# A change to a kernel

A Trainium2 kernel in raw Bass. Each change is traced through the code before it is run; then its result is given, and at the end why.

## The inputs

From the reference program:

~~~python
D_MODEL = 1024
BATCH = 1
SEQ = 512
DEPTH = 2
GRID_W = 64
CTX_LEN = 256
ROPE_BASE = 10000.0
ALPHA = (2 * DEPTH) ** 0.25
BETA = (8 * DEPTH) ** -0.25
N_EVEN = (DEPTH + 1) // 2
N_ODD = DEPTH // 2
Q_BLOCK = 128
EPS = 1e-5
NEG = -1e30
H_MLA = 8
MLA_NOPE = 64
MLA_ROPE = 32
MLA_V = 64
MLA_Q_LORA = 384
MLA_KV_LORA = 256
H_RET = 4
RET_DK = 128
RET_DV = 128
RET_CHUNK = 128
AB_IN = MLA_Q_LORA + MLA_KV_LORA + MLA_ROPE + 2 * H_RET * RET_DK + 2 * H_RET * RET_DV
AB_MIX = H_MLA * MLA_V + H_RET * RET_DV
H_M = 8
M_DK = 64
M_DV = 128
M_CHUNK = 64
CONV_W = 3
M_IN = 2 * H_M * M_DK + 2 * H_M * M_DV + 4 * H_M
M_MIX = H_M * M_DV
D_FF = -(-8 * D_MODEL // (3 * 256)) * 256
kernel_name = 'hybrid_mla_retention_mlstm_dit'
_drawn_inputs = setup_inputs
def setup_inputs(seed: int = 0) -> dict:
    key = jax.random.key(seed)
    ks = jax.random.split(key, 24)
    f32 = jnp.float32
    D = D_MODEL
    def nrm(k, shape, s):
        return s * jax.random.normal(k, shape, f32)
    ret_base = jnp.log1p(-(2.0 ** (-5.0 - jnp.arange(H_RET, dtype=f32))))
    f_lin = jnp.linspace(3.0, 6.0, H_M, dtype=f32)
    zeros_h = jnp.zeros((H_M,), f32)
    gate_base = jnp.stack([zeros_h, f_lin, zeros_h, f_lin])
    return {
        'x': nrm(ks[0], (BATCH, SEQ, D), 1.0),
        'c': nrm(ks[1], (BATCH, D), 1.0),
        'ctx': nrm(ks[2], (BATCH, CTX_LEN, D), 1.0),
        'c_ctx': nrm(ks[3], (D,), 1.0),
        'mod_w': nrm(ks[4], (DEPTH, D, 6 * D), 0.5 * D ** -0.5),
        'mod_b': nrm(ks[5], (DEPTH, 6 * D), 0.02),
        'ln_g': 1.0 + nrm(ks[6], (DEPTH, 2, D), 0.02),
        'ln_b': nrm(ks[7], (DEPTH, 2, D), 0.02),
        'ffn_w_in': nrm(ks[8], (DEPTH, D, 2 * D_FF), D ** -0.5),
        'ffn_w_out': nrm(ks[9], (DEPTH, D_FF, D), BETA * D_FF ** -0.5),
        'ab_w_in': nrm(ks[10], (N_EVEN, D, AB_IN), D ** -0.5),
        'mla_q_norm': 1.0 + nrm(ks[11], (N_EVEN, MLA_Q_LORA), 0.02),
        'mla_w_uq': nrm(ks[12], (N_EVEN, MLA_Q_LORA, H_MLA * (MLA_NOPE + MLA_ROPE)), MLA_Q_LORA ** -0.5),
        'mla_kv_norm': 1.0 + nrm(ks[13], (N_EVEN, MLA_KV_LORA), 0.02),
        'mla_w_ukv': nrm(ks[14], (N_EVEN, MLA_KV_LORA, H_MLA * (MLA_NOPE + MLA_V)), MLA_KV_LORA ** -0.5),
        'ret_log_decay': ret_base * (1.0 + nrm(ks[15], (N_EVEN, 2, H_RET), 0.05)),
        'ab_w_out': nrm(ks[16], (N_EVEN, AB_MIX, D), BETA * AB_MIX ** -0.5),
        'm_w_in': nrm(ks[17], (N_ODD, D, M_IN), D ** -0.5),
        'm_conv_w': nrm(ks[18], (N_ODD, CONV_W, 2 * H_M * M_DK), CONV_W ** -0.5),
        'm_conv_b': nrm(ks[19], (N_ODD, 2 * H_M * M_DK), 0.02),
        'm_gate_b': gate_base[None] + nrm(ks[20], (N_ODD, 4, H_M), 0.1),
        'm_norm_g': 1.0 + nrm(ks[21], (N_ODD, M_MIX), 0.02),
        'm_w_out': nrm(ks[22], (N_ODD, M_MIX, D), BETA * M_MIX ** -0.5),
    }
def setup_inputs(seed=0):
    import zlib
    import numpy as np
    out = dict(_drawn_inputs(seed))
    spreads = {}
    factors = {'ctx': 3.534,
     'c_ctx': 2.898,
     'mod_b': 4.931,
     'mla_q_norm': 8.0,
     'mla_w_uq': 8.0,
     'mla_kv_norm': 8.0,
     'mla_w_ukv': 3.29,
     'ret_log_decay': 3.245,
     'm_conv_b': 8.0,
     'm_norm_g': 8.0}
    for name, (base, spread) in spreads.items():
        noise = np.random.default_rng([zlib.crc32(name.encode()), seed]).standard_normal(out[name].shape)
        drawn = base * np.exp(spread * noise) if base else spread * noise
        out[name] = __import__('jax').numpy.asarray(drawn.astype(out[name].dtype))
    for name, factor in factors.items():
        out[name] = (out[name] * factor).astype(out[name].dtype)
    return out
~~~

## The kernel

This version passes the check below. Parts that the changes do not touch are left out, as marked.

~~~python
from contextlib import ExitStack
import numpy as np
import concourse.bass as bass
from concourse import mybir
F32 = mybir.dt.float32
F32R = mybir.dt.float32r
ALU = mybir.AluOpType
ACT = mybir.ActivationFunctionType
AX = mybir.AxisListType
P = 128
D = 1024
KD = D // P
LAT, CTX = 512, 256
T = LAT + CTX
TT = T // P
LT = LAT // P
# ... lines 17 to 21 left out
H_MLA, NOPE, ROPE, MLA_V = 8, 64, 32, 64
DQ = NOPE + ROPE
Q_LORA, KV_LORA = 384, 256
KQ, KKV = Q_LORA // P, KV_LORA // P
H_RET, RET_D = 4, 128
H_M, M_DK, M_DV = 8, 64, 128
D_FF = -(-8 * D // (3 * 256)) * 256
FC = D_FF // P
THIRDS = ((0, 8), (8, 8), (16, FC - 16))
RING = 4
UNIT = 1024
C_KR = Q_LORA + KV_LORA
C_RQ = C_KR + ROPE
C_RK = C_RQ + H_RET * RET_D
C_RV = C_RK + H_RET * RET_D
C_RG = C_RV + H_RET * RET_D
C_MK = H_M * M_DK
C_MV = 2 * H_M * M_DK
C_MO = C_MV + H_M * M_DV
C_MG = C_MO + H_M * M_DV
V_C, V_CC, V_LG, V_LB = 0, 8, 16, 48
V_QN, V_KVN, V_CW, V_CB, V_NG = 80, 83, 85, 109, 117
V_ROWS = 125
REL_W = 896
# ... lines 46 to 87 left out
def build(nc, x, c, ctx, c_ctx, mod_w, mod_b, ln_g, ln_b, ffn_w_in, ffn_w_out, ab_w_in, mla_q_norm, mla_w_uq,
# ... lines 89 to 91 left out
    def sb(name, shape, dt=F32, at=None):
        return (at or es).enter_context(nc.sbuf_tensor(name, shape, dt))
    def under(*specs):
        st = ExitStack()
        r = [sb(name, shape, dt, at=st) for name, shape, dt in specs]
        st.close()
        return r if len(r) > 1 else r[0]
# ... lines 99 to 105 left out
    ring = sb("ring", [P, RING, UNIT])
# ... lines 107 to 117 left out
    _, nx, whi1 = under(("nx_pad", [P, 2 * LAT], F32), ("nx", [P, 2, LAT], F32R), ("whi1", [P, 2, UNIT], F32R))
# ... lines 119 to 123 left out
    ph = phase()
# ... lines 125 to 146 left out
    sb("wsp_in0_rest", [P, 4 * UNIT - TT * H_RET * RET_D], at=m0)
    cosM = sb("cosM", [P, 2, LAT], at=m0)
    ph = phase()
# ... lines 150 to 165 left out
    ph = phase()
    _, wsp_out0 = under(("wsp_out0_pad", [P, 320], F32), ("wsp_out0", [P, 2, 2, UNIT], F32R))
# ... lines 168 to 171 left out
    Q_ROPE, Q_NOPE, KV_NOPE, KV_V = 0, H_MLA * ROPE, 0, H_MLA * NOPE
# ... lines 173 to 180 left out
    m1 = phase()
    oT_a, hb = under(("oT_a", [P, KD // 2, LAT], F32R), ("hb", [P, LT, D], F32))
    _, oT_c = under(("oT_c_pad", [P, KD // 2 * LAT], F32), ("oT_c", [P, 2, LAT], F32R))
    hT1 = sb("hT1", [P, KD, T], F32R, at=m1)
    hlo_out1 = under(("hlo_out1", [P, KD, LAT], F32R))
    mq = sb("mq", [P, H_M // 2, LAT], at=m1)
    mk = sb("mk", [P, H_M // 2, T], at=m1)
    wgr, wgf, wg, selr = under(("wgr", [P, KD, 4 * H_M], F32), ("wgf", [P, KD, P], F32), ("wg", [P, 2, KD, P], F32R),
                               ("selr", [P, SEL_W], F32))
    mv = sb("mv", [P, TT, H_M, M_DV + 1], at=m1)
    hlo1 = under(("hlo1", [P, KD, T], F32R))
    hlo1_raw = under(("hlo1_raw", [P, KD, T], F32))
    mo = sb("mo", [P, LT, H_M * M_DV], at=m1)
    qs = sb("qs", [P, 2, 2, LAT], at=m1)
    acol = sb("acol", [P, 2, LT, H_M], at=m1)
    wcol = sb("wcol", [P, 2, TT, H_M], at=m1)
    fcol = sb("fcol", [P, 2, LT, H_M], at=m1)
    negm = lnbuf[:, :, :].rearrange("p a t -> p (a t)")[:, 0:2 * LAT].rearrange("p (d t) -> p d t", d=2)
    ph = phase()
    wlo1 = sb("wlo1", [P, 2, UNIT], F32R, at=ph)
    gb = sb("gb", [P, 1], at=ph)
    qr = under(("qr", [P, 2, LAT], F32))
    cpad = sb("cpad", [P, 2, T + 4], at=ph)
    cacc = sb("cacc", [P, 2, T + 2], at=ph)
    li = sb("li", [P, 2, T], at=ph)
    lf = sb("lf", [P, 2, T], at=ph)
# ... lines 207 to 226 stand in the diff
    hhi = sb("hhi", [P, KD, T], F32R, at=ph)
    hlo_raw = under(("hlo_raw", [P, KD, T], F32))
    hlo = sb("hlo", [P, KD, T], F32R, at=ph)
    ZW = T + 4
    uhi, ulo = under(("uhi", [P, 8, T], F32R), ("ulo", [P, 8, T], F32R))
    zhi, zlo = sb("zhi", [P, KD, ZW], F32R, at=ph), sb("zlo", [P, KD, ZW], F32R, at=ph)
    wsplit = sb("wsplit", [P, RING, 2, UNIT], F32R, at=ph)
# ... lines 234 to 237 left out
    def w_part(s, part):
        return wsplit[:, (s + 2) % RING, part, :]
    def hidden(third, j):
        return (u0[:, 0, :], u0[:, 1, :]) if third == 0 and j == 0 else (uhi[:, j, :], ulo[:, j, :])
    ph = phase()
# ... lines 243 to 252 left out
    PS = [es.enter_context(nc.psum_tensor(f"ps{i}", [P, 1024], F32)) for i in range(4)]
    def half(i):
        return PS[i // 2][:, 512 * (i % 2):512 * (i % 2) + 512]
    def fin_bank(t, q):
        return half(2 * t + 1 - q)
    N_IN0, N_OUT, N_FFN, N_IN1 = 22, KD, sum(2 * nj + KD for _, nj in THIRDS), 24
    STAGES = (("mod00", KD), ("mod01", KD), ("in0", N_IN0), ("mod03", KD), ("mod04", KD), ("mod02", KD), ("mod10", KD),
              ("mod11", KD), ("mod05", KD), ("mod14", KD), ("mod15", KD), ("out0", N_OUT), ("ffn0", N_FFN), ("mod12", KD), ("mod13", KD), ("in1", N_IN1),
              ("out1", N_OUT), ("ffn1", N_FFN))
    NB = {}
    UB = {}
# ... lines 264 to 266 left out
    for stage, count in STAGES:
        NB[stage], UB[stage], SB[stage] = len(freed_by), u, v
# ... lines 269 to 277 left out
    for stage, _ in STAGES:
# ... lines 279 to 294 left out
    def view(slot, k):
        return ring[:, slot, :].rearrange("p (k n) -> p k n", k=k)
    landed = [sem(f"landed{i}") for i in range(RING)]
    consts_in, tabs_in, x_in, wq_in, wkv_in, gate_in = (sem(s) for s in ("consts_in", "tabs_in", "x_in", "wq_in", "wkv_in", "gate_in"))
    unit_done = sem("unit_done")
# ... lines 300 to 316 left out
    gate_mm, gate_ev, f_ev, conv_done, silu_ev, vg_ev, pad_ok = (sem(s) for s in ("gate_mm", "gate_ev", "f_ev", "conv_done", "silu_ev", "vg_ev", "pad_ok"))
    ls_in, ls_ln, rows_ok, floor_in, floor_ok, tr_mm, tr_ev = (sem(s) for s in ("ls_in", "ls_ln", "rows_ok", "floor_in", "floor_ok", "tr_mm", "tr_ev"))
    row_zero, nx_hi, nx_lo, wr_in, wr_exp, qr_in, qx_hi, qx_lo, sel_ok = (sem(s) for s in ("row_zero", "nx_hi", "nx_lo", "wr_in", "wr_exp", "qr_in", "qx_hi", "qx_lo", "sel_ok"))
    m_kt, m_kw, m_mb, mexp, msel, m_qb, m_q, m_s, m_p, m_u, m_st = (sem(s) for s in ("m_kt", "m_kw", "m_mb", "mexp", "msel", "m_qb", "m_q", "m_s", "m_p", "m_u", "m_st"))
    m_o, m_num, mvar, mrstd, mn_done = (sem(s) for s in ("m_o", "m_num", "mvar", "mrstd", "mn_done"))
# ... lines 322 to 327 left out
    NF = len(F_COLS)
# ... lines 329 to 343 left out
    M_SCALE, R_SCALE, A_SCALE = M_DK ** -0.5, RET_D ** -0.5, DQ ** -0.5
# ... lines 345 to 367 left out
    NORM_ENDS = (2, 4, 6, 8)
# ... lines 369 to 371 left out
    def _(sp):
        def unit(n, dst, src):
            sp.dma_start(dst, src).then_inc(landed[n % RING], 16)
        def slot_free(n):
            if n >= RING:
                direct, i = freed_by[n - RING]
                sp.wait_ge(unit_done if direct else lo_made, i + 1)
# ... lines 379 to 385 left out
        w_in = ab_w_in[0].rearrange("(k p) n -> p k n", p=P)
        for f, c0 in enumerate(F_COLS):
            n, w = NB["in0"] + f, P
            if c0 == C_KR:
                c0, w = C_KR - NOPE, DQ
# ... lines 391 to 403 left out
        for i in range(8):
            n, c0 = NB["in0"] + NF + i, (C_RV, C_RG)[i // 4]
# ... lines 406 to 408 left out
        sp.wait_ge(unit_done, UB["in0"] + N_IN0)
# ... lines 410 to 419 left out
        for m in range(KD):
            n = NB["out0"] + m
            slot_free(n)
            unit(n, view(n % RING, KD), w_out[:, :, m * P:(m + 1) * P])
        def ffn_units(l):
# ... lines 425 to 428 left out
            for third, (j0, nj) in enumerate(THIRDS):
                start = 0
                if third == 0:
                    for s in range(4):
                        slot_free(first + s)
                        c0 = (j0 + s // 2) * P + (s % 2) * D_FF
                        n = (first + s) % RING
                        unit(n, view(n, KD), w_up[:, :, c0:c0 + P])
                    start = 1
                with sp.Fori(start, nj // 2) as it:
                    for s in range(4):
                        sp.wait_ge(lo_made, it * 4 + (U + s - RING + 1))
                        n = (first + s) % RING
                        unit(n, view(n, KD), w_up[:, :, bass.ds(it * (2 * P) + ((j0 + s // 2) * P + (s % 2) * D_FF), P)])
                U += 2 * nj
                with sp.Fori(0, 2) as it:
                    for s in range(4):
                        sp.wait_ge(lo_made, it * 4 + (U + s - RING + 1))
                        n = (first + s) % RING
                        dst = ring[:, n, 0:nj * P].rearrange("p (k n) -> p k n", k=nj)
                        unit(n, dst, w_dn[:, j0:j0 + nj, bass.ds(it * (4 * P) + s * P, P)])
# ... lines 450 to 453 left out
        w_in = m_w_in[0].rearrange("(k p) n -> p k n", p=P)
        for i in range(N_IN1):
            n = NB["in1"] + i
# ... lines 457 to 467 stand in the diff
            slot_free(n)
            unit(n, view(n % RING, KD), w_out[:, :, m * P:(m + 1) * P])
        ffn_units(1)
        made = {"d": 0, "p": 0}
        for by, t, q in FIN_OUT:
            made[by] += 1
            sp.wait_ge(fin_dve if by == "d" else fin_pool, made[by])
            cols = slice(512 * q, 512 * (q + 1))
            sp.dma_start(out[0, t * P:(t + 1) * P, cols], orow[:, t, cols]).then_inc(out_st, 16)
        sp.wait_ge(out_st, 16 * len(FIN_OUT))
    @block.tensor
    def _(pe):
        pe.sem_inc(ffn_tile, TILE_CREDIT)
        def loaded(n):
            pe.wait_ge(landed[n % RING], 16 * (n // RING + 1))
# ... lines 483 to 486 left out
        def mod_rows(l, g, pair, first=0, end=KD):
            for k in range(first, end):
                n = NB[f"mod{l}{g}"] + k
                loaded(n)
                for b in range(4):
                    mm = pe.matmul(pair[32 * b:32 * b + 2, 256 * b:256 * (b + 1)], s_kv[:, k, :], ring[:, n % RING, 256 * b:256 * (b + 1)],
                                   start=(k == 0), stop=(k == KD - 1))
                mm.then_inc(unit_done, 1)
        def mod_rows_stacked(l, g, bank, first=0, end=KD):
            for k in range(first, end):
                n = NB[f"mod{l}{g}"] + k
                loaded(n)
                for b in range(4):
                    mm = pe.matmul(bank[32 * b:32 * b + 2, 0:256], s_kv[:, k, :], ring[:, n % RING, 256 * b:256 * (b + 1)],
                                   start=(k == 0), stop=(k == KD - 1))
                mm.then_inc(unit_done, 1)
# ... lines 503 to 526 left out
        def three(dst, hi_lo_pairs, first, last):
            (s_hi, m_hi), (s_lo, m_lo) = hi_lo_pairs
            pe.matmul(dst, s_hi, m_hi, start=first, stop=False)
            pe.matmul(dst, s_hi, m_lo, start=False, stop=False)
            return pe.matmul(dst, s_lo, m_hi, start=False, stop=last)
        def split_unit(stage, i):
            pe.wait_ge(lo_made, SB[stage] + i + 1)
# ... lines 534 to 551 left out
        def feature_chunk(f, ks):
            hi = DQ if f == 5 else P
            split_unit("in0", f)
# ... lines 555 to 559 left out
            if k == KD - 1:
                mm.then_inc(unit_done, 1)
        for f in range(NF):
# ... lines 563 to 570 left out
            elif f >= 2:
# ... lines 572 to 582 left out
                pe.wait_ge(ip_ev, 6)
                pe.wait_ge(tabs_in, 16 * 4)
                rotate(0, half(6), rot_mla, rot_source(5), NOPE, DQ, rope_mm, rope_ev)
# ... lines 586 to 592 stand in the diff
                for k in (2 * q, 2 * q + 1):
                    w_hi, w_lo = (wsp[a][:, i % 2, 512 * (k % 2):512 * (k % 2) + 512] for a in range(2))
                    for t, b in banks:
                        if k == 0:
                            ready(b)
# ... lines 598 to 603 stand in the diff
        rotate(8, half(6), rot_ret, rot_source(13), 0, P, rope_mm, rope_ev)
        def rg_ready_for(b):
            if b < 4:
# ... lines 607 to 609 left out
        token_major("in0", NF + 4, [(0, 0), (1, 1), (2, 2), (3, 3), (4, 6), (5, 7)], *in0_parts, rg_ready_for)
        def ret_scores(h):
            pe.wait_ge(rope_done, 6 + h)
            for i, (j, seg) in enumerate(RET_TILES):
# ... lines 614 to 638 left out
        mod_rows(0, 3, PS[2], 0, RING)
        ret_scores(0)
        mod_rows(0, 3, PS[2], RING, KD)
# ... lines 642 to 655 left out
        for m, (kind, i) in enumerate(MLA):
# ... lines 657 to 671 left out
            else:
                nk, k0 = (KKV, KQ) if kind == "k_nope" else (KQ, 0)
                for k in range(nk):
                    w, c0 = {"q_rope": (wuq, Q_ROPE), "q_nope": (wuq, Q_NOPE), "k_nope": (wukv, KV_NOPE)}[kind]
# ... lines 676 to 747 left out
                    mod_columns(*ATT_MODS[q], half(7))
        def turn_chunk(l, c, source):
            for t in range(NT[l] // P):
                mm = pe.transpose(oT_bank(l, c)[:, t * P:(t + 1) * P], source(c, t), ident)
            mm.then_inc(oT_mm, 1)
        def m_source(c, t):
            return mo[:, t, c * P:(c + 1) * P]
        def out_projection(l, source, h_lo, wsp):
            for c in (rg_chunks(0) if l == 0 else range(4, KD)):
                if l == 1 and c == 4:
                    pe.wait_ge(m_num, LT * NP)
                if l == 1 and c % 2 == 0:
                    pe.wait_ge(mn_done, c // 2 + 1)
# ... lines 761 to 763 left out
            for m in range(KD):
# ... lines 765 to 768 left out
                split_unit(f"out{l}", m)
                for k in range(KD):
                    if m == 0:
                        pe.wait_ge(oT_ev, KD * l + k + 1)
                    w_hi, w_lo = (wsp[:, a, m % 2, k * P:(k + 1) * P] for a in range(2))
                    mm = project(op_pair(m), w_hi, w_lo, out_hi(l, k), h_lo[:, k, :], k == 0, k == KD - 1, SEGS[l])
                mm.then_inc(unit_done, 1)
        def ln_sums(i):
            l = i // 2
            for q, (src, ready, count) in enumerate(((s1, ln_sum1, i + 1), (s2, ln_sum2, KD * (i + 1)))):
                pe.wait_ge(ready, count)
# ... lines 780 to 782 left out
        def ffn(l):
            U, J = FB[l], JB[l]
            z0 = ZB[l] + KD
            for third, (j0, nj) in enumerate(THIRDS):
                def tile(s, k, hi, lo, last):
                    return project(PS[s], w_part(s, 0)[:, k * P:(k + 1) * P], w_part(s, 1)[:, k * P:(k + 1) * P], hi, lo, k == 0, last, SEGS[l])
                def late_tile(s, k):
                    ws = slice(k * P, (k + 1) * P)
# ... lines 791 to 865 left out
        for k in range(KD + 2 * LAG):
            if k < KD:
                pe.wait_ge(input_lo, 2 * KD + k + 1)
            for f, kf in ((0, k), (1, k - LAG)):
                if 0 <= kf < KD:
                    if kf == 0:
                        split_unit("in1", f)
                    mm = m_chunk(f, kf)
                    if kf == KD - 1:
                        mm.then_inc(unit_done, 1)
            kf = k - 2 * LAG
            if 0 <= kf < KD:
                if kf == 0:
                    pe.wait_ge(gate_lo, 1)
                mm = project(PS[3], wg[:, 0, kf, :], wg[:, 1, kf, :], hT1[:, kf, :], hlo1[:, kf, :], kf == 0, kf == KD - 1, ALL_SEGS)
# ... lines 881 to 883 left out
        for f in range(2, 8):
# ... lines 885 to 892 left out
            split_unit("in1", f)
            for k in range(KD):
                mm = m_chunk(f, k)
            mm.then_inc(unit_done, 1)
        in1_parts = ((whi1, wlo1), hT1, hlo1)
        token_major("in1", 8, [(t, t) for t in (4, 5, 0, 1, 2, 3)], *in1_parts, lambda b: pe.wait_ge(f_ev, (7, 8, 6)[b // 2]))
# ... lines 899 to 909 left out
        pe.wait_ge(wr_exp, 1)
        for d in range(2):
            for t in range(TT):
# ... lines 913 to 935 stand in the diff
            mm.then_inc(m_kt, 1)
        def max_rows(p, b):
            if b:
                pe.wait_ge(mexp, 4 * p + 2)
# ... lines 940 to 946 stand in the diff
                mm = pe.matmul(half(d), sel_head(2 * p + b), nx[0:NROW, d, :], start=True, stop=True)
            mm.then_inc(m_mb, 1)
        def query_rows(p):
            pe.wait_ge(m_kw, p + 1)
            if p == 0:
                pe.wait_ge(qx_lo, 1)
            for d in range(2):
                mm = pe.matmul(half(2 + d), sel_pair(p), qx[0:NROW, d, :], start=True, stop=True)
            mm.then_inc(m_qb, 1)
        def m_scores(p):
            pe.wait_ge(mexp, 4 * p + 4)
            for c in range(LT):
                for b in range(2):
                    rows, cols = slice(M_DK * b, M_DK * (b + 1)), slice(c * P, (c + 1) * P)
                    mm = pe.matmul(half(b)[:, cols], mk[rows, p, cols], mq[rows, p, cols], start=True, stop=True)
            mm.then_inc(m_s, 1)
        def m_updates(p):
            pe.wait_ge(m_q, p + 1)
            pe.wait_ge(m_p, p + 1)
            for d in range(2):
                for n in range(LT):
                    js = (LT, LT + 1) if n == 0 else (order_tile(d, n - 1),)
                    bank, at = (half(2 + d), (M_DV + 1) * n) if n < LT - 1 else (half(0), (M_DV + 1) * d)
                    for j in js:
                        for b in range(2):
                            rows = slice(M_DK * b, M_DK * (b + 1))
                            mm = pe.matmul(bank[rows, at:at + M_DV + 1], kw[:, p % 2, d, j, rows], mv[:, j, 2 * p + b, :],
                                           start=(j == js[0]), stop=(j == js[-1]))
            mm.then_inc(m_u, 1)
# ... lines 976 to 982 stand in the diff
                pe.wait_ge(m_st, p + 1)
            cols = slice(c * P, (c + 1) * P)
            def dst(b, d):
                at = 512 * b + (M_DV + 1) * d
                return out_bank(i)[:, at:at + M_DV + 1]
            for d in range(2):
                n = order_tile(d, c)
                for b in range(2):
                    rows = slice(M_DK * b, M_DK * (b + 1))
                    pe.matmul(dst(b, d), qs[rows, p % 2, d, cols], stt_[rows, p % 2, d, n, :], start=(d == 0), stop=False,
                              skip_group_check=True)
            for d in range(2):
                for b in range(2):
# ... lines 996 to 1006 stand in the diff
            if p < NP:
                key_rows(p)
                max_rows(p, 0)
            m_values(i)
            if p < NP:
                query_rows(p)
                max_rows(p, 1)
            m_values(i + 1)
            if p < NP:
                m_scores(p)
# ... lines 1017 to 1020 left out
            if p == NP:
                for c in range(4):
                    if c % 2 == 0:
                        pe.wait_ge(mn_done, c // 2 + 1)
# ... lines 1025 to 1050 left out
    def _(act):
# ... lines 1052 to 1057 left out
        rows = [(c[0], V_C, 8), (c_ctx, V_CC, 8), (ln_g.rearrange("l s n -> (l s n)"), V_LG, 32),
# ... lines 1059 to 1061 left out
        for src, at, nr in rows:
# ... lines 1063 to 1070 left out
        def split_high(stage, i, w_hi, width=UNIT):
            n = NB[stage] + i
            act.wait_ge(landed[n % RING], 16 * (n // RING + 1))
            if i >= 2:
                act.wait_ge(unit_done, UB[stage] + i - 1)
            act.activation(w_hi[:, i % 2, :], ring[:, n % RING, :], ACT.Copy).then_inc(hi_made, 1)
        def next_input(i, hi, raw, scale, bias, ready, first, split=None):
            segs = ALL_SEGS if i < 3 else SEGS[1]
            split_after = {0: (0, 1), 2: (6, 7)}.get(i)
            for k in range(KD):
                act.wait_ge(ready, first + k + 1)
# ... lines 1082 to 1094 left out
        def strips(h):
# ... lines 1096 to 1099 left out
            act.activation(stripb, stripb, ACT.Exp, scale=lgc[:, 1, lgb:lgb + 1]).then_inc(strip_exp, 1)
        def strips_end(h):
            lgb = H_RET + h
            act.wait_ge(strip_in, 2 * h + 2)
            act.activation(stripb[:, 0:S2_W], rel[:, 0:S2_W], ACT.Exp, scale=lgc[:, 1, lgb:lgb + 1],
                           bias=lgc[:, 3, lgb:lgb + 1]).then_inc(strip_exp, 1)
        def inverse_rms(i, k):
            act.wait_ge(rms_mm, i + 1)
            act.activation(rms[:, i, :], PS[3][:, 0:T], ACT.Ln, scale=1.0 / (k * P), bias=epsc[:, :]).then_inc(rms_ln, 1)
            act.wait_ge(rms_ln, i + 1)
            act.activation(rms[:, i, :], rms[:, i, :], ACT.Exp, scale=-0.5).then_inc(rms_ready, 1)
# ... lines 1111 to 1139 left out
        act.wait_ge(unit_done, UB["in0"] + NF + 8)
# ... lines 1141 to 1165 left out
        for m, (kind, i) in enumerate(MLA):
            if m == 3:
                act.wait_ge(ret_var, 1)
                step(act.activation(rrs[:, :], rmv[:, :, 1], ACT.Ln, bias=epsc[:, :]))
                act.activation(rrs[:, :], rrs[:, :], ACT.Exp, scale=-0.5).then_inc(ret_rstd, 1)
# ... lines 1171 to 1211 left out
        def layer_norm(i):
# ... lines 1213 to 1220 left out
            act.activation(lnr[:, 0:nt], lnr[:, 0:nt], ACT.Exp, scale=-0.5).then_inc(ln_rstd, 1)
# ... lines 1222 to 1230 left out
        def ffn_split(l, u, s, width, n_of):
            act.wait_ge(landed[(NB[f"ffn{l}"] + s) % RING], n_of)
            if not isinstance(u, int) or u - 3 + TILE_CREDIT > 0:
                act.wait_ge(ffn_tile, u + (TILE_CREDIT - 3))
            act.activation(w_part(s, 0)[:, 0:width], ring[:, (NB[f"ffn{l}"] + s) % RING, 0:width], ACT.Copy).then_inc(hi_made, 1)
        def ffn_split_static(l, v, width):
            ffn_split(l, FT[l] + v, v % 4, width, 16 * ((NB[f"ffn{l}"] + v) // RING + 1))
        def out_projection(l, w_hi):
# ... lines 1239 to 1260 left out
            act.wait_ge(unit_done, UB[f"out{l}"] + KD)
# ... lines 1262 to 1264 left out
        def ffn(l):
# ... lines 1266 to 1278 left out
            def between(k):
# ... lines 1280 to 1347 left out
        for g, dst in enumerate((li, gt, li, gt)):
            act.activation(dst[0:H_M, g // 2, :], PS[3][32 * g:32 * g + H_M, 0:T], ACT.Identity,
                           bias=gb[32 * g:32 * g + H_M, :]).then_inc(gate_ev, 1)
        def conv_in(f):
            if f >= 2:
                split_high("in1", f + 2, whi1)
            act.wait_ge(unit_done, UB["in1"] + f + 1)
# ... lines 1355 to 1362 left out
        def conv_out(f):
            act.wait_ge(conv_done, f + 1)
            bias = vcol[:, V_CB + f:V_CB + f + 1]
            if f < 4:
                act.activation(mq[:, f, :], cacc[:, f % 2, 0:LAT], ACT.Silu, bias=bias).then_inc(silu_ev, 1)
            else:
                act.activation(mk[:, f - 4, 0:LAT], cacc[:, f % 2, 0:LAT], ACT.Silu, bias=bias)
                act.activation(mk[:, f - 4, LAT:T], cacc[:, f % 2, LAT + 2:T + 2], ACT.Silu, bias=bias).then_inc(silu_ev, 1)
        conv_in(0)
        split_high("in1", 3, whi1)
        act.wait_ge(ls_in, 1)
        step(act.activation(lf[0:H_M, :, :], gbc[0:H_M, :, :], ACT.Exp))
        act.activation(lf[0:H_M, :, :], lf[0:H_M, :, :], ACT.Ln, bias=onec[0:H_M, :]).then_inc(ls_ln, 1)
# ... lines 1376 to 1381 left out
        split_high("in1", 10, whi1)
        act.wait_ge(floor_in, 1)
        act.activation(gbc[0:H_M, :, 0:LAT], gbc[0:H_M, :, 0:LAT], ACT.Exp, scale=-1.0).then_inc(floor_ok, 1)
        act.wait_ge(wr_in, 1)
        act.activation(wr[0:H_M, 0, 0:LAT - P], wr[0:H_M, 0, 0:LAT - P], ACT.Exp)
        act.activation(wr[0:H_M, 1, P:LAT], wr[0:H_M, 1, P:LAT], ACT.Exp)
        act.activation(wr[0:H_M, :, LAT:T], wr[0:H_M, :, LAT:T], ACT.Exp).then_inc(wr_exp, 1)
        act.wait_ge(qr_in, 1)
        step(act.activation(qr[0:H_M, :, :], qr[0:H_M, :, :], ACT.Exp))
        act.wait_ge(row_zero, 2)
        act.activation(qx[0:H_M, :, :], qr[0:H_M, :, :], ACT.Copy).then_inc(qx_hi, 1)
        act.wait_ge(rows_ok, 1)
# ... lines 1394 to 1413 stand in the diff
            cols = slice(LT * NORM_ENDS[i - 1] if i else 0, LT * NORM_ENDS[i])
            step(act.activation(mrs[:, cols], mmv[:, cols, 1], ACT.Ln, bias=epsc[:, :]))
            act.activation(mrs[:, cols], mrs[:, cols], ACT.Exp, scale=-0.5).then_inc(mrstd, 1)
        def m_exps(p, b):
            h = 2 * p + b
            act.wait_ge(m_mb, h + 1)
            if p >= 2:
                act.wait_ge(m_o, LT * (p - 1))
            for d in range(2):
                for c in range(LT):
                    cols = slice(c * P, (c + 1) * P)
# ... lines 1425 to 1431 stand in the diff
                m_exps(p, 0)
            if p >= 2:
                m_inverse_std(p - 2)
# ... lines 1435 to 1440 left out
        for i, k in enumerate(FIN_POOL):
# ... lines 1442 to 1450 left out
    def _(dve):
# ... lines 1452 to 1467 left out
        def mod_rows(l, g, pair):
            dve.wait_ge(unit_done, UB[f"mod{l}{g}"] + KD)
# ... lines 1470 to 1472 left out
        def mod_rows_stacked(l, g, bank):
            dve.wait_ge(unit_done, UB[f"mod{l}{g}"] + KD)
# ... lines 1475 to 1553 left out
        def ret_weigh(h):
            if h >= 2:
                dve.wait_ge(ret_o, h - 1)
            for i, (j, seg) in enumerate(RET_TILES):
# ... lines 1558 to 1561 left out
                if seg == 0 and j >= LT:
                    c0 = REL_W + P * (TT - 1 - j)
                else:
                    c0 = (LAT - P) - P * (j - LT * seg)
                dve.scalar_tensor_tensor(pt[:, h % 2, ret_off(j, seg):ret_off(j, seg) + w], half(s % 4)[:, 0:w], R_SCALE,
                                         strip[:, h % 2, c0:c0 + w], ALU.mult, ALU.mult).then_inc(ret_p, 1)
# ... lines 1568 to 1733 left out
        def out_projection(l, in_lo):
# ... lines 1735 to 1752 left out
            for m in range(KD):
                dve.wait_ge(unit_done, UB[f"out{l}"] + m + 1)
# ... lines 1755 to 1765 left out
        def final_norm():
# ... lines 1767 to 1785 left out
            for t, q in FIN_DVE:
                dve.wait_ge(out_mm, LT * q + t + 1)
                cols = slice(512 * q, 512 * (q + 1))
# ... lines 1789 to 1868 left out
        later = slice(P, LAT), slice(0, LAT - P)
        first = slice(0, P), slice(LAT - P, LAT)
        sent = slice(0, LAT - P), slice(P, LAT)
        unsent = slice(LAT - P, LAT), slice(0, P)
# ... lines 1873 to 1893 left out
        dve.tensor_copy(acol[:, :, :, :], half(7)[:, 0:2 * LT * H_M].rearrange("p (d t h) -> p d t h", d=2, t=LT)).then_inc(tr_ev, 1)
        dve.tensor_copy(fcol[:, :, :, :], half(7)[:, 2 * LT * H_M:4 * LT * H_M].rearrange("p (d t h) -> p d t h", d=2, t=LT)).then_inc(tr_ev, 1)
        dve.tensor_scalar(wcol[:, :, :, :], half(7)[:, 4 * LT * H_M:(4 * LT + 2 * TT) * H_M].rearrange("p (d t h) -> p d t h", d=2, t=TT),
                          M_SCALE, None, ALU.mult).then_inc(tr_ev, 1)
        def m_keys(p):
            dve.wait_ge(m_kt, p + 1)
            src = PS[1][:, 0:T].rearrange("p (t b k) -> p t b k", t=TT, b=2)
            for d in range(2):
                w = wcol[:, d, :, 2 * p:2 * p + 2].unsqueeze(3).broadcast_to((P, TT, 2, M_DK))
                ins = dve.tensor_tensor(kw[:, p % 2, d, :, :].rearrange("p t (b k) -> p t b k", b=2), src, w, ALU.mult)
            ins.then_inc(m_kw, 1)
        def m_queries(p):
            dve.wait_ge(m_qb, p + 1)
            for d in range(2):
                a = P - 1 if d == 0 else P
                dve.tensor_tensor(qs[:, p % 2, d, :], half(2 + d), mq[:, p, :], ALU.mult)
                ins = dve.tensor_copy(dcol[:, p % 2, d, 0:LT - 1], half(2 + d)[:, a:a + P * (LT - 2) + 1:P])
            ins.then_inc(m_q, 1)
        def m_weigh(p):
            dve.wait_ge(m_s, p + 1)
            for b in range(2):
                for d in range(2):
                    dve.wait_ge(msel, 4 * p + 2 * b + d + 1)
                    ins = dve.scalar_tensor_tensor(pe_[:, p % 2, b, d, :], half(b), M_SCALE, pe_[:, p % 2, b, d, :], ALU.mult, ALU.mult)
            ins.then_inc(m_p, 1)
        def m_states(p):
            dve.wait_ge(m_u, p + 1)
            for n in range(LT):
                for d in range(2):
                    bank, at = (half(2 + d), (M_DV + 1) * n) if n < LT - 1 else (half(0), (M_DV + 1) * d)
                    new = bank[:, at:at + M_DV + 1]
                    if n == 0:
                        ins = dve.tensor_copy(stt_[:, p % 2, d, 0, :], new)
                    else:
                        q = n - 1 if d == 0 else LT - 1 - n
                        ins = dve.scalar_tensor_tensor(stt_[:, p % 2, d, n, :], stt_[:, p % 2, d, n - 1, :], dcol[:, p % 2, d, q:q + 1],
                                                       new, ALU.mult, ALU.add)
                if n < LT - 1:
                    step(ins)
            ins.then_inc(m_st, 1)
        def m_denominators(i):
            p, c = divmod(i, LT)
            dve.wait_ge(m_o, i + 1)
            den_ = out_bank(i)[:, :].rearrange("p (b n) -> p b n", b=2)[:, :, M_DV:2 * M_DV + 2:M_DV + 1]
            dd = dab[:, i % 2, :, :]
# ... lines 1939 to 1942 left out
            for b in range(2):
                at = 512 * b
                ins = dve.tensor_scalar(hbt[:, i % 2, b, 0, :], out_bank(i)[:, at:at + M_DV], dd[:, b, 0:1], None, ALU.mult)
            step(ins)
            for b in range(2):
                at = 512 * b + M_DV + 1
                cols_ = slice((2 * p + b) * M_DV, (2 * p + b + 1) * M_DV)
                ins = dve.scalar_tensor_tensor(hb[:, c, cols_], out_bank(i)[:, at:at + M_DV], dd[:, b, 1:2], hbt[:, i % 2, b, 0, :],
                                               ALU.mult, ALU.add)
            ins.then_inc(m_num, 1)
        def m_stats(i):
            p, c = divmod(i, LT)
            dve.wait_ge(m_num, i + 1)
            for h in (2 * p, 2 * p + 1):
                ins = dve.bn_stats(mst[:, h * LT + c, :], hb[:, c, h * M_DV:(h + 1) * M_DV])
# ... lines 1958 to 1989 left out
        for h in (H_M - 2, H_M - 1):
            for t in range(LT):
                j = h * LT + t
                dst = hb[:, t, h * M_DV:(h + 1) * M_DV]
                ins = dve.tensor_scalar(dst, dst, mmv[:, j, 0:1], mrs[:, j:j + 1], ALU.subtract, ALU.mult)
        step(ins)
        cols = slice((H_M - 2) * M_DV, H_M * M_DV)
        dve.wait_ge(mn_done, NP - 1)
        dve.tensor_tensor(mo[:, :, cols], mo[:, :, cols], hb[:, :, cols], ALU.mult).then_inc(mn_done, 1)
        gains(2)
        out_projection(1, hlo_out1)
        ffn(1)
    @block.gpsimd
    def _(pool):
        def scale_chunk(k):
# ... lines 2005 to 2016 left out
        def split_low(stage, i, w_hi, w_lo):
            n = NB[stage] + i
            pool.wait_ge(hi_made, SB[stage] + i + 1)
            pool.tensor_tensor(w_lo[:, i % 2, :], ring[:, n % RING, :], w_hi[:, i % 2, :].bitcast(F32),
                               ALU.subtract).then_inc(lo_made, 1)
        def ffn_low(l, u, s, width):
            pool.wait_ge(hi_made, u)
            pool.tensor_tensor(w_part(s, 1)[:, 0:width], ring[:, (NB[f"ffn{l}"] + s) % RING, 0:width],
                               w_part(s, 0)[:, 0:width].bitcast(F32), ALU.subtract).then_inc(lo_made, 1)
        def out_projection(l, wsp):
            split_low(f"out{l}", 0, wsp[:, 0], wsp[:, 1])
            split_low(f"out{l}", 1, wsp[:, 0], wsp[:, 1])
            for m in range(KD):
                if m + 2 < KD:
                    split_low(f"out{l}", m + 2, wsp[:, 0], wsp[:, 1])
                else:
                    ffn_low(l, FB[l] + m + 2 - KD + 1, m + 2 - KD, UNIT)
                ln_sum(2 * l, m)
            for v in (2, 3):
                ffn_low(l, FB[l] + v + 1, v, UNIT)
# ... lines 2037 to 2045 left out
        def ffn(l):
# ... lines 2047 to 2049 left out
            low(FB[l] + 5, 0, UNIT)
            low(FB[l] + 6, 1, UNIT)
            for k in range(KD):
                residual_chunk(2 * l, k)
                if k in (2, 4):
                    low(FB[l] + 6 + k // 2, 1 + k // 2, UNIT)
            with pool.Fori(KD // 4, full // 4) as it:
                for s in range(4):
                    low(it * 4 + (FB[l] + s + 1), s, UNIT)
# ... lines 2059 to 2071 left out
        pool.wait_ge(xa_done, KD)
        for i in range(N_ATT):
            pool.wait_ge(att_r, i + 1)
            a = 0 if i % TT < LT else LAT
# ... lines 2076 to 2081 stand in the diff
        split_low("in1", 1, whi1, wlo1)
        for s in range(2):
            pool.memset(cpad[:, s, 0:1], 0.0)
            pool.memset(cpad[:, s, LAT + 1:LAT + 3], 0.0).then_inc(pad_ok, 1)
            pool.memset(cpad[:, s, T + 3:T + 4], 0.0).then_inc(pad_ok, 1)
        for i in range(2, N_IN1):
            split_low("in1", i, whi1, wlo1)
            if i == 8:
                pool.wait_ge(input_full, 3 * KD)
                pool.memset(qx[0:NROW, :, :].bitcast(F32), 0.0).then_inc(row_zero, 1)
                pool.memset(nx[0:NROW, :, :].bitcast(F32), 0.0).then_inc(row_zero, 1)
            if i == 14:
# ... lines 2094 to 2108 stand in the diff
                for t in range(LT):
                    j = h * LT + t
                    dst = hb[:, t, h * M_DV:(h + 1) * M_DV]
                    ins = pool.tensor_scalar(dst, dst, mmv[:, j, 0:1], mrs[:, j:j + 1], ALU.subtract, ALU.mult)
            ins.then_inc(pool_step, 1)
# ... lines 2114 to 2120 stand in the diff
            if p < NP:
                m_select(p, 0)
            if p < NP:
                m_select(p, 1)
# ... lines 2125 to 2128 left out
        for i, k in enumerate(FIN_POOL):
# ... lines 2130 to 2133 left out
        for i, (t, q) in enumerate(FIN_ACT):
            pool.wait_ge(fin_scaled, i + 1)
            cols = slice(512 * q, 512 * (q + 1))
            pool.tensor_tensor(orow[:, t, cols], orow[:, t, cols], bfin[:, cols], ALU.add).then_inc(fin_pool, 1)
# ... lines 2138 to 2157 left out
~~~

## The check

Each version is built for the chip and then run in the instruction-level simulator with its race detector on. The run must end, and the outputs must be finite and agree with the reference within bounds. A version can fail by a data race, a semaphore race, a deadlock, NaN or inf, wrong values, a read of memory that it has not written, or a refusal by the build. The simulator fills memory that was never written with NaN and refuses most reads of bytes that still belong to an earlier tile. The race detector takes semaphore waits and drains, with what follows from them, as order. Queue order serves between TensorE's matmuls and transposes, except in the row-tile case below; on another engine it does not order a compute instruction's write after an earlier compute instruction's read, whatever the distance. It also counts as data races, when nothing orders them, two engines on one PSUM bank and 32-partition quadrant, reads included; two matmuls from different row tiles of one tiling mode into one bank and quadrant; and two Pool instructions in which different Q7 cores both read or both write the same 16 partitions, the cores being counted from each operand's start partition. A wait on an engine's compute instruction covers its earlier compute instructions. Most reads of SBUF or PSUM bytes last written under another tensor's name are refused, padding included.

## Change 1, to the kernel above

~~~diff
--- before.py
+++ after.py
@@ -207,20 +207,22 @@
     gt = sb("gt", [P, 2, T], at=ph)
     gbc = sb("gbc", [P, 2, T], at=ph)
     wr = lf
+    sb("qx_pad", [P, 16], at=ph)
     qx = sb("qx", [P, 2, LAT], F32R, at=ph)
     ph.close()
     ph = phase()
     _, wsp_out1 = under(("wsp_out1_pad", [P, 816], F32), ("wsp_out1", [P, 2, 2, UNIT], F32R))
-    pe_ = sb("pe", [P, 2, 2, 2, LAT], at=ph)
-    kw = sb("kw", [P, 2, 2, TT, P], at=ph)
-    stt_ = sb("states", [P, 2, 2, LT, M_DV + 1], at=ph)
-    hbt = sb("hbt", [P, 2, 2, 2, M_DV], at=ph)
-    dab = sb("dab", [P, 2, 2, 2], at=ph)
-    dcol = sb("dcol", [P, 2, 2, LT], at=ph)
     mst = sb("mst", [P, LT * H_M, 6], at=ph)
     mmv = sb("mmv", [P, LT * H_M, 2], at=ph)
     mrs = sb("mrs", [P, LT * H_M], at=ph)
-    oT_b = sb("oT_b", [P, 2, LAT], F32R, at=ph)
+    hbt = sb("hbt", [P, 2, 2, 2, M_DV], at=ph)
+    dab = sb("dab", [P, 2, 2, 2], at=ph)
+    sb("wlo_rest", [P, 2 * UNIT - (LT * H_M * 9 + 8 * M_DV + 8)], at=ph)
+    pe_ = sb("pe", [P, 2, 2, 2, LAT], at=ph)
+    kw = sb("kw", [P, 2, 2, TT, P], at=ph)
+    oT_b = under(("oT_b", [P, 2, LAT], F32R))
+    stt_ = sb("states", [P, 2, 2, LT, M_DV + 1], at=ph)
+    dcol = sb("dcol", [P, 2, 2, LT], at=ph)
     ph.close()
     m1.close()
     ph = phase()
@@ -457,11 +459,10 @@
             slot_free(n)
             if i < 8:
                 unit(n, view(n % RING, KD), w_in[:, :, i * P:(i + 1) * P])
-            elif i >= 16:
-                unit(n, ring[:, n % RING, :], w_in[:, i - 16, C_MO:C_MO + H_M * M_DV])
             else:
                 g, q = (i - 8) // 4, (i - 8) % 4
-                unit(n, view(n % RING, 2), w_in[:, 2 * q:2 * q + 2, C_MV + g * 512:C_MV + (g + 1) * 512])
+                c0 = (C_MV, C_MV + 512, C_MO, C_MO + 512)[g]
+                unit(n, view(n % RING, 2), w_in[:, 2 * q:2 * q + 2, c0:c0 + 512])
         w_out = m_w_out[0].rearrange("(k p) n -> p k n", p=P)
         for m in range(KD):
             n = NB["out1"] + m
@@ -586,7 +587,7 @@
             if f >= 7:
                 pe.wait_ge(ip_ev, f)
                 rotate(f - 6, half(6 + (f - 6) % 2), rot_ret, rot_source(f - 1), 0, P, rope_mm, rope_ev)
-        def token_major(stage, i0, banks, wsp, h_hi, h_lo, ready):
+        def token_major(stage, i0, banks, wsp, h_hi, h_lo, ready, between=()):
             for q in range(4):
                 i = i0 + q
                 split_unit(stage, i)
@@ -598,6 +599,9 @@
                         cols = slice(t * P, (t + 1) * P)
                         mm = three(half(b), ((h_hi[:, k, cols], w_hi), (h_lo[:, k, cols], w_lo)), k == 0, k == KD - 1)
                 mm.then_inc(unit_done, 1)
+                if between:
+                    for part in between[q]:
+                        part(0)
         in0_parts = ((wsp_in0[:, 0], wsp_in0[:, 1]), hx[:, 0], hx[:, 1])
         token_major("in0", NF, [(0, 0), (1, 1), (4, 4), (5, 5), (2, 2), (3, 3)], *in0_parts,
                     lambda b: pe.wait_ge(ip_ev, NF if b in (2, 3) else NF - 1))
@@ -913,23 +917,15 @@
                 at = (4 * LT + d * TT + t) * H_M
                 mm = pe.transpose(half(7)[:, at:at + H_M], wr[0:H_M, d, t * P:(t + 1) * P], ident[0:H_M, 0:H_M])
         mm.then_inc(tr_mm, 1)
-        v1 = {6: lambda: None, 7: lambda: pe.wait_ge(tr_ev, 3), 0: lambda: pe.wait_ge(vg_ev, 1), 1: lambda: pe.wait_ge(vg_ev, 1),
-              2: lambda: pe.wait_ge(vg_ev, 2), 3: lambda: pe.wait_ge(vg_ev, 2)}
-        token_major("in1", 12, [(0, 6), (1, 7), (2, 0), (3, 1), (4, 2), (5, 3)], *in1_parts, lambda b: v1[b]())
-        for k in range(KD):
-            split_unit("in1", 16 + k)
-            for b in (4, 5, 6, 7, 0, 1, 2, 3):
-                if k == 0:
-                    pe.wait_ge(vg_ev, {2: 3, 3: 4, 0: 5, 1: 6}[b // 2])
-                cols, c0 = slice((b // 2) * P, (b // 2 + 1) * P), 512 * (b % 2)
-                mm = three(half(b), ((hT1[:, k, cols], whi1[:, k % 2, c0:c0 + 512]), (hlo1[:, k, cols], wlo1[:, k % 2, c0:c0 + 512])),
-                           k == 0, k == KD - 1)
-            mm.then_inc(unit_done, 1)
+        v1 = {6: lambda: None, 7: lambda: pe.wait_ge(tr_ev, 3), 4: lambda: pe.wait_ge(vg_ev, 1), 5: lambda: pe.wait_ge(vg_ev, 1),
+              0: lambda: pe.wait_ge(vg_ev, 2), 1: lambda: pe.wait_ge(vg_ev, 2)}
+        token_major("in1", 12, [(2, 6), (3, 7), (0, 4), (1, 5), (4, 0), (5, 1)], *in1_parts, lambda b: v1[b]())
+        token_major("in1", 16, [(2, 2), (3, 3), (0, 0), (1, 1)], *in1_parts, lambda b: pe.wait_ge(vg_ev, 4 - b // 2))
         def key_rows(p):
             if p:
                 pe.wait_ge(m_st, p)
             else:
-                pe.wait_ge(vg_ev, 10)
+                pe.wait_ge(vg_ev, 8)
                 pe.wait_ge(silu_ev, 8)
             for t in range(TT):
                 mm = pe.transpose(PS[1][:, t * P:(t + 1) * P], mk[:, p, t * P:(t + 1) * P], ident)
@@ -940,7 +936,7 @@
             elif p:
                 pe.wait_ge(m_st, p)
             else:
-                pe.wait_ge(vg_ev, 9)
+                pe.wait_ge(vg_ev, 7)
                 pe.wait_ge(sel_ok, 1)
                 pe.wait_ge(nx_lo, 1)
             for d in range(2):
@@ -976,7 +972,7 @@
         def m_values(i):
             p, c = divmod(i, LT)
             if i < 2:
-                pe.wait_ge(vg_ev, 8)
+                pe.wait_ge(vg_ev, 9 + i)
             else:
                 pe.wait_ge(m_num, i - 1)
             if c == 0:
@@ -996,11 +992,8 @@
                     mm = pe.matmul(dst(b, d), pe_[:, p % 2, b, d, cols], mv[:, c, 2 * p + b, :], start=False, stop=True,
                                    skip_group_check=True)
             mm.then_inc(m_o, 1)
-        key_rows(0)
-        max_rows(0, 0)
-        query_rows(0)
-        max_rows(0, 1)
-        m_scores(0)
+        token_major("in1", 20, [(2, 6), (3, 7), (0, 4), (1, 5)], *in1_parts, lambda b: pe.wait_ge(vg_ev, 5 if b >= 6 else 6),
+                    ((key_rows, lambda p: max_rows(p, 0)), (query_rows, lambda p: max_rows(p, 1)), (m_scores,), ()))
         m_updates(0)
         for p in range(1, NP + 1):
             i = LT * (p - 1)
@@ -1394,20 +1387,25 @@
         act.activation(nx[0:H_M, :, :], negm[0:H_M, :, :], ACT.Copy).then_inc(nx_hi, 1)
         act.activation(selx[0:NROW, 0:SEL_W // (T - LAT), LAT:T], selr[0:NROW, :].rearrange("p (k n) -> p k n", n=T - LAT),
                        ACT.Copy).then_inc(sel_ok, 1)
-        pairs = ((0, 1, 2), (3, 0, 1))
+        pairs = (((2, 2), (0, 0), (1, 1)), ((2, 0), (1, 3), (0, 2)))
         for g in range(2):
             for i in range(11 if g == 0 else 14, 14 + 4 * g):
                 split_high("in1", i, whi1)
-            for i, b in enumerate(pairs[g]):
+            for i, b in pairs[g]:
                 for q in range(2):
                     ins = act.activation(mv[:, 2 * i + q, 4 * g:4 * g + 4, 0:M_DV],
                                          half(2 * b + q).rearrange("p (h d) -> p h d", h=4), ACT.Copy)
                 ins.then_inc(vg_ev, 1)
-        for i in range(18, N_IN1):
+        def out_gates(g):
+            act.wait_ge(unit_done, UB["in1"] + 20 + 4 * g)
+            for t in range(LT):
+                ins = act.activation(mo[:, t, 512 * g:512 * (g + 1)], half(4 * g + t), ACT.Sigmoid)
+                if t % 2:
+                    ins.then_inc(vg_ev, 1)
+        for i in range(18, 22):
             split_high("in1", i, whi1)
-        act.wait_ge(unit_done, UB["in1"] + N_IN1)
-        for t in (2, 3, 0, 1):
-            act.activation(mo[:, t, :], PS[t][:, :], ACT.Sigmoid).then_inc(vg_ev, 1)
+        out_gates(0)
+        split_high("in1", 22, whi1)
         act.wait_ge(tr_ev, 3)
         def m_inverse_std(i):
             act.wait_ge(mvar, i + 1)
@@ -1425,7 +1423,9 @@
                     ins = act.activation(pe_[:, p % 2, b, d, cols], half(d)[:, cols], ACT.Exp, bias=acol[:, d, c, h:h + 1])
                 ins.then_inc(mexp, 1)
         m_exps(0, 0)
+        split_high("in1", 23, whi1)
         m_exps(0, 1)
+        out_gates(1)
         for p in range(1, NP + 1):
             i = LT * (p - 1)
             if p < NP:
@@ -2076,6 +2076,13 @@
             pool.tensor_scalar(probs(i)[:, a:T], probs(i)[:, a:T], den[:, 1, i:i + 1], None, ALU.mult).then_inc(att_p, 1)
         out_projection(0, wsp_out0)
         ffn(0)
+        def m_select(p, b):
+            for d in range(2):
+                pool.wait_ge(mexp, 4 * p + 2 * b + d + 1)
+                blk = pe_[:, p % 2, b, d, :].rearrange("p (c t) -> p c t", t=P)
+                sign = 1 if d == 0 else -1
+                pool.affine_select(out=blk, in_=blk, pattern=[[0, LT], [sign, P]], compare_op=ALU.is_ge, fill=0.0, base=0,
+                                   channel_multiplier=-sign).then_inc(msel, 1)
         pool.wait_ge(z_ev, ZB[1])
         pool.memset(wg[:, :, :, :].bitcast(F32), 0.0).then_inc(gate_zero, 1)
         split_low("in1", 0, whi1, wlo1)
@@ -2094,15 +2101,10 @@
                 pool.wait_ge(gate_mm, 1)
                 pool.wait_ge(sel_ok, 1)
                 pool.memset(mv[:, :, :, M_DV:M_DV + 1], 1.0).then_inc(ones_ok, 1)
+            if i == N_IN1 - 2:
+                m_select(0, 0)
             if 4 <= i < 4 + KD:
                 residual_chunk(1, i - 4)
-        def m_select(p, b):
-            for d in range(2):
-                pool.wait_ge(mexp, 4 * p + 2 * b + d + 1)
-                blk = pe_[:, p % 2, b, d, :].rearrange("p (c t) -> p c t", t=P)
-                sign = 1 if d == 0 else -1
-                pool.affine_select(out=blk, in_=blk, pattern=[[0, LT], [sign, P]], compare_op=ALU.is_ge, fill=0.0, base=0,
-                                   channel_multiplier=-sign).then_inc(msel, 1)
         def m_normalise(p):
             pool.wait_ge(mrstd, p + 1)
             for h in (2 * p, 2 * p + 1):
@@ -2114,7 +2116,6 @@
             pool.wait_ge(pool_step, 1 + p)
             cols = slice(2 * p * M_DV, (2 * p + 2) * M_DV)
             pool.tensor_tensor(mo[:, :, cols], mo[:, :, cols], hb[:, :, cols], ALU.mult).then_inc(mn_done, 1)
-        m_select(0, 0)
         m_select(0, 1)
         for p in range(1, NP + 1):
             i = LT * (p - 1)
~~~

### Trace

1. Hunks in the diff's order.
 - Layout: `qx_pad` (16 words) goes before `qx`. `mst`, `mmv`, `mrs`, `hbt`, `dab` move to the front of the phase, with filler `wlo_rest`. `pe_` and `kw` move up, and `oT_b` now aliases `stt_`.
 - SP: units 16..23 of in1 become two-k, 512-column blocks at `C_MO` and `C_MO + 512`.
 - PE `token_major` gains `between`.
 - PE in1: new banks for units 12..15, output gates in units 16..19 and 20..23, with pair-0 work placed between the last four. The `vg_ev` counts change.
 - ACT: new `pairs`, `out_gates(g)`, and splits 22 and 23 interleaved with `m_exps`.
 - Pool: `m_select(0, 0)` moves inside the split loop at i = 22.

2. Front of the layout. `mst` 192 + `mmv` 64 + `mrs` 32 = 288 words; `hbt` 1024 and `dab` 8 give 1320. The filler is 2048 - 1320 = 728, so this group covers `wlo1` exactly. `pe_` is 2048..6144, `kw` 6144..9216, and `stt_` starts at 9216. `hbt` is written after `dve.wait_ge(m_o, i + 1)`. `m_o` comes from `m_values`, issued after unit 23 on PE, so the last `wlo1` read precedes it. That front group closes.

3. Does `pe_` for p = 0 now hit live bytes? It covers `gb`, `cpad`, `qr` and part of `cacc`. ACT waits `tr_ev` 3 and `m_mb` 1 before `m_exps(0, 0)`, and `m_mb` follows PE's wait on `nx_lo`. The DVE line that reads `qr` for `qx_lo` is left out, so its place before `nx_lo` or `tr_ev` cannot be confirmed. Left there, with no verdict resting on it.

4. Does the new `hbt` place meet `wsp_out1`, at 816..4912? They share 816..1312. The ACT lines deciding when out1 is first split are left out. `m_inverse_std` waits `mvar`, which lies behind `m_num`, but its last call is not printed. Open, no guess made.

5. Bank hand-over. Units 8..11 fill halves 4,5,0,1,2,3 by tile. `pairs[0]` drains PS[2], PS[0], PS[1], giving `vg_ev` 1, 2, 3. Units 12..15 use (2,6),(3,7),(0,4),(1,5),(4,0),(5,1). Halves 4,5 wait for 1 and halves 0,1 for 2, which match. `pairs[1]` drains PS[0] into tiles 4,5 (4), PS[3] into 2,3 (5) and PS[2] into 0,1 (6), also matching. Units 16..19 use halves 2,3 at `vg_ev` 3 and halves 0,1 at 4. Units 20..23 use halves 6,7 at 5 and 4,5 at 6. Every count agrees.

6. Gates. `out_gates(0)` reads halves 0..3, raising `vg_ev` to 7 and 8. `key_rows(0)` on PS[1] waits 8 and `max_rows(0, 0)` on halves 0,1 waits 7. `out_gates(1)` reads halves 4..7, raising 9 and 10, which `m_values(0)` and `m_values(1)` wait for. The open groups in halves 4..7 and the pair-0 products in halves 0..3 lie in different banks, so no `has_written` clear crosses over (the Trainium skill's PSUM page puts the zero region at one bank).

7. Can it hang? Split 22 on ACT needs unit 20 done; PE issues unit 20 with `vg_ev` 6 already met. After it come `key_rows(0)` and `max_rows(0, 0)`, giving `m_mb` 1, so `m_exps(0, 0)` runs. Pool passes split_low 22, then `m_select(0, 0)` meets `mexp` 2. Split 23 needs unit 21, which precedes `query_rows`. `m_exps(0, 1)` needs `max_rows(0, 1)`, which needs `mexp` 2. `m_scores` then gets `mexp` 4, and unit 23 follows. No cycle.

8. What else does early evacuation write? `ACT.Sigmoid` writes `mo[:, t, 512 * g:512 * (g + 1)]`. The allocation lines are, in order, `mv = sb("mv", ...)`, `hlo1 = under(("hlo1", [P, KD, T], F32R))`, `hlo1_raw = under(...)`, `mo = sb("mo", [P, LT, H_M * M_DV], at=m1)`, `qs = sb(...)`. `under` opens its own stack, allocates and closes, so the next `sb` takes the same address. `mo` thus starts where `hlo1` starts. `hlo1` is 8 * 768 = 6144 words, equal to `mo` 4096 + `qs` 2048.

9. Is `hlo1` dead by then? The removed ACT line was `act.wait_ge(unit_done, UB["in1"] + N_IN1)`: all 24 units finished before any `mo` write. Now `out_gates(0)` waits only `UB["in1"] + 20`, so units 0..19 are done. Units 20..23 still take `*in1_parts`, that is `hlo1`, as `h_lo`, read by the third matmul of `three`.

10. Words by hand. `out_gates(0)` writes 1024t..1024t+511: 0..511, 1024..1535, 2048..2559, 3072..3583. Unit 20 has k = 0, 1 with tiles 2,3,0,1: it reads `hlo1` words 0..511 and 768..1279. The overlap is 0..511 and 1024..1279. Unit 21 (k = 2, 3) reads 1536..2047 and 2304..2815, overlapping 2304..2559. Unit 22 (k = 4, 5) reads 3072..3583 and 3840..4351, overlapping 3072..3583.

11. Does anything order unit 20 against `out_gates(0)`? Unit 20 on PE waits `lo_made` for unit 20 and `vg_ev` 5 or 6. Split 20 on ACT comes before split 21 and `out_gates(0)`, so none of those waits depends on the Sigmoids. ACT waits `unit_done` 20, raised by unit 19 and not by unit 20. Neither direction has an edge. ACT first runs split 21 and then Sigmoid t = 0 on words 0..511, while PE, once low part 20 is there, streams unit 20 through those same words.

12. Unit 21 is worse in kind: `key_rows(0)` sits before it on PE and waits `vg_ev` 8, so its `hlo1` reads certainly follow the `mo` writes and find Sigmoid output under another name. Unit 20's unordered pair comes earlier in the program, however, and holds on every schedule.

13. Forecast. Banks, counts and progress hold. The removed full `unit_done` wait was what kept `mo` off `hlo1`. The first fault met should be the PE read of `hlo1` in unit 20 against the ACT write of `mo`, a data race. A refused read of foreign bytes at unit 21, or at unit 20 if the write lands first, is second.

Verdict before the run: it fails with a data race (chance of passing: 4 in 100).

### Result

The version failed with a data race.

~~~text
RaceCondition: Single-core race (core 0)
WRITE(mo) without proper synchronization with prior op READ(hlo1) which is PE instruction #6588, but this WRITE is only synchronized with PE instructions through #6579.
Prior Instruction I-6676 :  PE Matmult out=[dt.float32@ps2_set:[[1024, 128], [1, 512]]] in=[dt.float32r@whi1_set:[[2048, 128], [1, 512]], dt.float32r@hlo1_set:[[6144, 128], [1, 128]]] start_tensor_calc=False stop_tensor_calc=False tile_size=(128, 128) tile_position=(0, 0) 
Current Instruction I-9733 : ACT Activation wait:S[unit_done]>=146 out=[dt.float32@mo_set:[[4096, 128], [1, 512]]] in=[dt.float32@ps0_set:[[1024, 128], [1, 512]], 0, 1, 0] func=ActivationFunctionType.Sigmoid 
~~~

## Trying a fix

Steps 9 to 11 found it: the ACT `mo` write (I-9733) waits `unit_done` 146, covering PE through #6579, while unit 20's `hlo1` read is PE #6588. The same slip: `qs`, on `hlo1` words 4096 up, is written after `query_rows(0)`, before units 22 and 23.

~~~diff
--- before.py
+++ after.py
@@ -189,28 +189,30 @@
                                ("selr", [P, SEL_W], F32))
     mv = sb("mv", [P, TT, H_M, M_DV + 1], at=m1)
-    hlo1 = under(("hlo1", [P, KD, T], F32R))
-    hlo1_raw = under(("hlo1_raw", [P, KD, T], F32))
-    mo = sb("mo", [P, LT, H_M * M_DV], at=m1)
-    qs = sb("qs", [P, 2, 2, LAT], at=m1)
-    acol = sb("acol", [P, 2, LT, H_M], at=m1)
-    wcol = sb("wcol", [P, 2, TT, H_M], at=m1)
-    fcol = sb("fcol", [P, 2, LT, H_M], at=m1)
     negm = lnbuf[:, :, :].rearrange("p a t -> p (a t)")[:, 0:2 * LAT].rearrange("p (d t) -> p d t", d=2)
     ph = phase()
-    wlo1 = sb("wlo1", [P, 2, UNIT], F32R, at=ph)
-    gb = sb("gb", [P, 1], at=ph)
+    li = sb("li", [P, 2, T], at=ph)
+    lf = sb("lf", [P, 2, T], at=ph)
+    cacc = sb("cacc", [P, 2, T + 2], at=ph)
     qr = under(("qr", [P, 2, LAT], F32))
     cpad = sb("cpad", [P, 2, T + 4], at=ph)
-    cacc = sb("cacc", [P, 2, T + 2], at=ph)
-    li = sb("li", [P, 2, T], at=ph)
-    lf = sb("lf", [P, 2, T], at=ph)
+    wlo1 = sb("wlo1", [P, 2, UNIT], F32R, at=ph)
+    hlo1_raw = under(("hlo1_raw", [P, KD, T], F32))
+    hlo1 = sb("hlo1", [P, KD, T], F32R, at=ph)
+    gb = sb("gb", [P, 1], at=ph)
     gt = sb("gt", [P, 2, T], at=ph)
     gbc = sb("gbc", [P, 2, T], at=ph)
     wr = lf
     sb("qx_pad", [P, 16], at=ph)
+    acol = sb("acol", [P, 2, LT, H_M], at=ph)
+    wcol = sb("wcol", [P, 2, TT, H_M], at=ph)
+    fcol = sb("fcol", [P, 2, LT, H_M], at=ph)
     qx = sb("qx", [P, 2, LAT], F32R, at=ph)
     ph.close()
     ph = phase()
-    _, wsp_out1 = under(("wsp_out1_pad", [P, 816], F32), ("wsp_out1", [P, 2, 2, UNIT], F32R))
+    _, wsp_out1 = under(("wsp_out1_pad", [P, 7184], F32), ("wsp_out1", [P, 2, 2, UNIT], F32R))
+    mo = sb("mo", [P, LT, H_M * M_DV], at=ph)
+    pe_ = sb("pe", [P, 2, 2, 2, LAT], at=ph)
+    qs = sb("qs", [P, 2, 2, LAT], at=ph)
+    stt_ = sb("states", [P, 2, 2, LT, M_DV + 1], at=ph)
     mst = sb("mst", [P, LT * H_M, 6], at=ph)
     mmv = sb("mmv", [P, LT * H_M, 2], at=ph)
@@ -218,10 +220,8 @@
     hbt = sb("hbt", [P, 2, 2, 2, M_DV], at=ph)
     dab = sb("dab", [P, 2, 2, 2], at=ph)
-    sb("wlo_rest", [P, 2 * UNIT - (LT * H_M * 9 + 8 * M_DV + 8)], at=ph)
-    pe_ = sb("pe", [P, 2, 2, 2, LAT], at=ph)
+    dcol = sb("dcol", [P, 2, 2, LT], at=ph)
+    sb("hlo1_rest", [P, 720], at=ph)
+    _, oT_b = under(("oT_b_pad", [P, 2576], F32), ("oT_b", [P, 2, LAT], F32R))
     kw = sb("kw", [P, 2, 2, TT, P], at=ph)
-    oT_b = under(("oT_b", [P, 2, LAT], F32R))
-    stt_ = sb("states", [P, 2, 2, LT, M_DV + 1], at=ph)
-    dcol = sb("dcol", [P, 2, 2, LT], at=ph)
     ph.close()
     m1.close()
@@ -1408,4 +1408,5 @@
         split_high("in1", 22, whi1)
         act.wait_ge(tr_ev, 3)
+        act.wait_ge(qx_lo, 1)
         def m_inverse_std(i):
             act.wait_ge(mvar, i + 1)
@@ -1905,4 +1906,6 @@
         def m_queries(p):
             dve.wait_ge(m_qb, p + 1)
+            if p == 0:
+                dve.wait_ge(unit_done, UB["in1"] + N_IN1)
             for d in range(2):
                 a = P - 1 if d == 0 else P
~~~

`mo`, `pe_` parity 0 and `kw` now lie on row and convolution scratch; only tensors first written after unit 23 lie on `wlo1` and `hlo1`. `m_queries(0)` gets that order from its new wait, which no in1 unit depends on. `kw` starts 14360 words into the phase, past `hlo1`, and the space total does not grow. The risk is moved scratch meeting a left-out reader, or `wsp_out1` meeting a late read of `pe_`, `qs` or `stt_`. Chance of passing: 57 in 100.

The patched version passed the check.

The run confirms that the check finds no fault left (simulator only; the patched version was not run on a chip). The patch cures the fault. It gives up `m_queries(0)` overlapping units 22 and 23. "before units 22 and 23" is false: no printed line orders the `qs` write against them. That race and `act.wait_ge(qx_lo, 1)`, which guards step 3's unprinted reader, were not tested alone. A `qs` and a `dcol` for p = 0 placed off `wlo1` and `hlo1` could replace the new DVE wait; `dcol`, which `m_queries(0)` also writes, now lies on `hlo1` words that unit 23 reads.

## Why change 1 failed

The deciding rule is the check's: order between engines comes only from semaphore waits and drains, and what follows from them. The Trainium skill's architecture page likewise calls unsynchronised access to one memory a real hazard. Before the change, the wait for all `N_IN1` units protected the shared words. A chip would be harmed: unit 21 waits behind `key_rows(0)` for `vg_ev` 8, so it multiplies gate values as `hlo1`.

The trace in hindsight. The forecast was right, and steps 8 to 11 decided it. Recounted, step 10's overlaps stand. The refused read of steps 12 and 13 was not reached; in the patched version `mo` has left those words.

One fault was missed. Step 8 puts `qs` on the end of `hlo1` but does not follow its writer. `qs` for p = 0 covers words 4096..5119, of which units 22 and 23 read 4096..4351 and 4608..5119, so `m_queries(0)` likely raced too (not run).

Steps 3 and 4 rested on left-out lines. The patched version adds a `qx_lo` wait for the first and moves `hbt` off `wsp_out1` for the second. Whether either was a fault stays open.

To carry over. When a change shortens a wait so that an engine writes earlier, list every buffer that shares the written addresses and check that the new count, or another wait, still orders its last use before the write. Do the same for other writers that are no longer ordered after those uses.
